# Two-layer token mixer with a top-2, sixteen-expert mixture-of-experts block

A Trainium2 kernel in raw Bass for eight cores, and a series of changes to it. Each change is traced through the code, then its result is given.

`Sched` records every operation with the SBUF cells and keys it reads and writes, gives it a token (an engine's index, or a DMA semaphore's value), and `emit` later turns those tokens into waits and increments. For each of two layers, three tiles pass through `mixer`, and then `moe` sorts token-expert pairs into blocks of 128 rows on DVE and PE, leaving the row indices in `idxg` and `idxs`, the gates in `gsl` and the expert table in `etab`. The blocks run in three lanes, each with its own `wg_l`, `wu_l` and `wd_l`; Pool reads `etab` into registers and loads an expert's weights only where the flag `cv` is 1. Per block, Pool gathers rows of `h2d`, PE runs the gate, up and down products, and Pool scatters the scaled rows with an accumulating DMA. `down` and `scatter` trail `gate_up` by one block.

## The inputs

The reference program's inputs, by name, type and shape, before any split over the cores:

~~~text
x: float32 [4, 4096, 2048]
mem: float32 [4, 256, 2048]
norm_mix: float32 [2, 2048]
norm_mem: float32 [2, 2048]
norm_ffn: float32 [2, 2048]
w_in: float32 [2, 2048, 10752]
v_gain: float32 [2, 8, 128]
w_spatial: float32 [2, 8, 128, 128]
b_spatial: float32 [2, 8, 128]
q_gain_b: float32 [2, 64]
k_gain_b: float32 [2, 64]
sinks: float32 [2, 16]
q_gain_c: float32 [2, 256]
k_gain_c: float32 [2, 256]
w_mem_kv: float32 [2, 2048, 2048]
w_branch: float32 [2, 3, 1024, 2048]
w_out: float32 [2, 2048, 2048]
w_router_group: float32 [2, 2048, 4]
b_router_group: float32 [2, 4]
w_router_expert: float32 [2, 2048, 16]
b_router_expert: float32 [2, 16]
w_gate_e: float32 [2, 16, 2048, 512]
w_up_e: float32 [2, 16, 2048, 512]
w_down_e: float32 [2, 16, 512, 2048]
~~~

## The kernel

This version passes the check below. Parts that the changes do not touch are left out, as marked.

~~~python
import numpy as np
import ml_dtypes
import concourse.bass as bass
import concourse.mybir as mybir
from concourse.bass_utils import run_bass_kernel_spmd
F32 = mybir.dt.float32
BF16 = mybir.dt.bfloat16
I32 = mybir.dt.int32
U32 = mybir.dt.uint32
AF = mybir.ActivationFunctionType
ALU = mybir.AluOpType
AX = mybir.AxisListType
ESZ = {F32: 4, BF16: 2, I32: 4, U32: 4}
D = 2048
NKC = 16
L = 2
IN_W = 10752
NB = 6
TT = NB * 128
HT = TT // 2
NT = 3
NBLK = NT * NB
TOK = NT * TT
EPS = 1e-6
NEG = -30000.0
NW = 4
NE = 16
LANES = 3
CELL = 32
class Sched:
    ENGS = ("pe", "act", "dve", "pool", "sp")
    MAXS = 128
    def __init__(self):
        self.ops = {e: [] for e in self.ENGS}
        self.src_id = {e: i for i, e in enumerate(self.ENGS)}
        self.src_name = list(self.ENGS)
        ncell = 262144 // CELL
        self.wsrc = np.full(ncell, -1, np.int32)
        self.wval = np.full(ncell, -1, np.int64)
        self.rd = np.full((self.MAXS, ncell), -1, np.int64)
        self.klast = {}
        self.kread = {}
        self.waited = {e: {} for e in self.ENGS}
        self.dma_val = {}
        self.signal = set()
        self.base = {}
        self.cache = {}
    def sid(self, name):
        if name not in self.src_id:
            self.src_id[name] = len(self.src_name)
            self.src_name.append(name)
        return self.src_id[name]
    def cells(self, ap):
        dims = tuple((int(a), int(b)) for a, b in ap.ap)
        key = (ap.tensor.name, str(ap.dtype), int(ap.offset), dims)
        c = self.cache.get(key)
        if c is not None:
            return c
        esz = ESZ[ap.dtype]
        base = self.base[ap.tensor.name]
        row = int(np.prod(ap.tensor.shape[1:]))
        off = int(ap.offset) % row
        free = [(s, n) for s, n in dims[1:] if n > 1 and s != 0]
        run = 1
        while free and free[-1][0] <= run:
            s, n = free.pop()
            run = (n - 1) * s + run
        starts = np.zeros(1, np.int64)
# ... lines 69 to 71 left out
        hi = (base + (off + starts + run) * esz - 1) // CELL
        span = int((hi - lo).max()) + 1
        c = lo[:, None] + np.arange(span)[None, :]
        c = np.unique(np.minimum(c, hi[:, None]))
        self.cache[key] = c
        return c
    def _need(self, eng, src, v, waits):
        if src == eng and eng == "pe":
            return
        if self.waited[eng].get(src, -1) >= v:
            return
        self.waited[eng][src] = v
        waits.append((src, v))
        if src in self.ENGS:
            self.signal.add((src, v))
    def op(self, eng, fn, r=(), w=(), dma=None, quiet=False):
        need = {}
        def want(src, v):
            if need.get(src, -1) < v:
                need[src] = v
        def last_writes(c):
            ws, wv = self.wsrc[c], self.wval[c]
            for s in np.unique(ws):
                if s >= 0:
                    want(self.src_name[s], int(wv[ws == s].max()))
        rc, wc, rk, wk = [], [], [], []
        for k in r:
            (rk if isinstance(k, (tuple, str)) else rc).append(k if isinstance(k, (tuple, str)) else self.cells(k))
        for k in w:
            (wk if isinstance(k, (tuple, str)) else wc).append(k if isinstance(k, (tuple, str)) else self.cells(k))
        for c in rc:
            last_writes(c)
        ns = len(self.src_name)
        for c in wc:
            last_writes(c)
# ... lines 107 to 109 left out
        for k in rk:
            t = self.klast.get(k)
            if t is not None:
                want(*t)
            if isinstance(k, tuple) and k[0] == "ps":
                for src, v in self.kread.get(k, {}).items():
                    if src != eng:
                        want(src, v)
        for k in wk:
            t = self.klast.get(k)
            if t is not None:
                want(*t)
            for src, v in self.kread.get(k, {}).items():
                want(src, v)
        idx = len(self.ops[eng])
        if dma is not None:
            prev = self.dma_val.get(dma, 0)
            if prev:
                want(dma, prev)
            tok = (dma, prev + 16)
            self.dma_val[dma] = prev + 16
        else:
            tok = (eng, idx)
        waits = []
        for src, v in need.items():
            self._need(eng, src, v, waits)
        self.ops[eng].append((fn, waits, dma))
        if quiet:
            return tok
        s = self.sid(tok[0])
        for c in rc:
            self.rd[s, c] = tok[1]
        for c in wc:
            self.wsrc[c] = s
            self.wval[c] = tok[1]
            self.rd[:, c] = -1
        for k in rk:
            self.kread.setdefault(k, {})[tok[0]] = tok[1]
        for k in wk:
            self.klast[k] = tok
            self.kread[k] = {}
        return tok
    def emit(self, nc, block, sems):
        sigval = {}
        for e in self.ENGS:
            c = 0
            for i in range(len(self.ops[e])):
                if (e, i) in self.signal:
                    c += 1
                    sigval[(e, i)] = c
        ENGS = self.ENGS
        def run(e, eng):
            for i, (fn, waits, dma) in enumerate(self.ops[e]):
                for (src, v) in waits:
                    if src in ENGS:
                        eng.wait_ge(sems[src], sigval[(src, v)])
                    else:
                        eng.wait_ge(sems[src], v)
                ins = fn(eng)
                if ins is None:
                    continue
                if dma is not None:
                    ins.then_inc(sems[dma], 16)
                elif (e, i) in self.signal:
                    ins.then_inc(sems[e], 1)
        @block.tensor
        def _(eng):
            run("pe", eng)
        @block.scalar
        def _(eng):
            run("act", eng)
        @block.vector
        def _(eng):
            run("dve", eng)
        @block.gpsimd
        def _(eng):
            run("pool", eng)
        @block.sync
        def _(eng):
            run("sp", eng)
def moe_blocks(ntok):
    n = (2 * ntok + NE * 127) // 128
    return (n + LANES - 1) // LANES * LANES
def build_program(sub=None):
    sub = sub or {}
    nlayers = sub.get("layers", L)
    nc = bass.Bass("TRN2", target_bir_lowering=False)
    S = Sched()
    def din(name, shape, dt=F32):
        return nc.dram_tensor(name, list(shape), dt, kind="ExternalInput").ap()
    x_in = din("x_in", [TOK, D])
    mem_in = din("mem_in", [256, D])
    norm_mix = din("norm_mix", [L, D])
# ... lines 203 to 216 left out
    w_rg = din("w_router_group", [L, D, 4])
    b_rg = din("b_router_group", [L, 4])
    w_re = din("w_router_expert", [L, D, 16])
    b_re = din("b_router_expert", [L, 16])
    w_gate_e = din("w_gate_e", [L, 16, D, 512])
    w_up_e = din("w_up_e", [L, 16, D, 512])
    w_down_e = din("w_down_e", [L, 16, 512, D])
    c_ident = din("c_ident", [128, 128])
    c_tril = din("c_tril", [128, 128])
    c_iota = din("c_iota", [128, 384])
    c_mb = din("c_mb", [4, 128, 128], BF16)
    out = nc.dram_tensor("out", [2048 + 128, D], F32, kind="ExternalOutput").ap()
    kvscr = nc.dram_tensor("kvscr", [L, 128, 4096], BF16, kind="Internal").ap()
    xd = nc.dram_tensor("xd", [TOK + 128, D], F32, kind="Internal").ap()
    h2d = nc.dram_tensor("h2d", [TOK, D], BF16, kind="Internal").ap()
    cur = [(nc.sbuf_base + 63) // 64 * 64]
    top = nc.sbuf_usable_end
    def at(name, shape, dt, addr):
        t = nc.alloc_sbuf_tensor_at(name, list(shape), dt, offset=addr)
        S.base[t.name] = addr
        return t
    def sb(name, shape, dt):
        n = int(np.prod(shape[1:])) * ESZ[dt]
        a = cur[0]
        cur[0] = (a + n + 31) // 32 * 32
        assert cur[0] <= top, (name, cur[0], top)
        return at(name, shape, dt, a)
    identf = sb("identf", [128, 128], F32)
    identb = sb("identb", [128, 128], BF16)
    onesb = sb("onesb", [128, 128], BF16)
    bdiag = sb("bdiag", [128, 128], BF16)
# ... lines 248 to 261 left out
    ssx = sb("ssx", [128, 8, 8], F32)
    mxv = sb("mxv", [128, NBLK, 8], F32)
    mxi = sb("mxi", [128, NBLK, 8], U32)
    gxi = sb("gxi", [128, 2, 8], U32)
    sumg = sb("sumg", [128, NBLK], F32)
    rt = sb("rt", [128, 2, 64], F32)
    NBM = max(moe_blocks(128 * 17), moe_blocks(128 * 16))
    idxg = sb("idxg", [128, NBM], I32)
    idxs = sb("idxs", [128, NBM], I32)
    gsl = sb("gsl", [128, NBM], F32)
    etab = sb("etab", [1, 2 * NBM], I32)
    A0 = (cur[0] + 63) // 64 * 64
    a = A0
# ... lines 275 to 289 left out
    AEND = a
# ... lines 291 to 295 left out
    kvc = at("kvc", [128, 4096], BF16, aK)
    xr = at("xr", [128, NB, D], F32, aX)
    LB = 49152
    wg_l = [at("wg%d" % i, [128, NKC, 512], BF16, A0 + i * LB) for i in range(LANES)]
    wu_l = [at("wu%d" % i, [128, NKC, 512], BF16, A0 + i * LB + 16384) for i in range(LANES)]
    wd_l = [at("wd%d" % i, [128, 4, D], BF16, A0 + i * LB + 32768) for i in range(LANES)]
    m = A0 + LANES * LB
    NHG = 4
    hg = [at("hg%d" % i, [128, D], BF16, m + i * 4096) for i in range(NHG)]
# ... lines 305 to 316 left out
    NP2 = 2 * 17
    m = A0 + LANES * LB
    U_ = at("U_", [128, NP2, 128], BF16, m)
    m += NP2 * 256
    RHS = at("RHS", [128, NP2, 5, NBM], BF16, m)
# ... lines 322 to 324 left out
    NTE = 17 * 16
# ... lines 326 to 346 left out
    ps = [nc.alloc_psum_tensor("ps%d" % i, [128, 512], F32) for i in range(8)]
    Y4 = Yr[:, :].rearrange("p (c t) -> p c t", t=TT)
    yA, yB, yC = Y4[:, 0:8], Y4[:, 8:16], Y4[:, 16:24]
    mT = Rr[:, :].rearrange("p (c t) -> p c t", t=TT)
    vn = Rr[:, 0:NB * 1024].rearrange("p (b c) -> p b c", c=1024)
    kn2 = Rr[:, 0:4 * 896].rearrange("p (k t) -> p k t", t=896)
    vb = Rr[:, 4 * 896:4 * 896 + 7 * 256].rearrange("p (s c) -> p s c", c=256)
    qbuf = Rr[:, 8 * TT:16 * TT].rearrange("p (c t) -> p c t", t=TT)
    kcT = kvc[:, 0:2048].rearrange("p (c m) -> p c m", m=256)
    vc = kvc[:, 2048:4096].rearrange("p (m c) -> p m c", c=1024)
    SCf = SCb[:, :].bitcast(F32)
    kvcf = kvc[:, :].bitcast(F32)
    io128 = iot[:, 0:128]
    io16 = iot[:, 0:16]
    pidx = iot[:, 128:129]
    io128x = iot[:, 130:130 + 18]
    def free_temps(i0, i1):
        for j in range(i0, i1):
            for nm in ("Pool_tmp_%d", "Pool_tmp_load_" + etab.name + "_%d"):
                try:
                    nc.free_register(bass.RegisterHandle(nm % j, mybir.EngineType.Pool))
                except (KeyError, ValueError, AssertionError):
                    pass
    bank_ctr = [0]
    def bank():
        i = bank_ctr[0] % 8
        bank_ctr[0] += 1
        return i
    dsem_ctr = [0]
    def dsem():
        i = dsem_ctr[0] % 8
        dsem_ctr[0] += 1
        return "d%d" % i
    def MM(b, out, lhsT, rhs, start, stop, **kw):
        return S.op("pe", lambda e: e.matmul(out, lhsT=lhsT, rhs=rhs, start=start, stop=stop, **kw), r=[lhsT, rhs], w=[("ps", b)])
    def TR(b, out, in_, ident):
        return S.op("pe", lambda e: e.transpose(out=out, in_=in_, identity=ident), r=[in_, ident], w=[("ps", b)])
    def pk(b):
        return [] if b is None else [("ps", b)]
    def ACTF(out, in_, func, b=None, scale=None, bias=None, accum=None):
        kw = {}
        rr = [] if b is not None else [in_]
        ww = [out]
        if scale is not None:
            kw["scale"] = scale
            if not isinstance(scale, float):
                rr.append(scale)
        if bias is not None:
            kw["bias"] = bias
            if not isinstance(bias, float):
                rr.append(bias)
        if accum is not None:
            kw["accum_out"] = accum
            ww.append(accum)
        return S.op("act", lambda e: e.activation(out=out, in_=in_, func=func, **kw), r=rr + pk(b), w=ww)
    def sbr(aps, b):
        return [x for x in aps if x.tensor.name[:2] != "ps"] + pk(b)
    def TT_(eng, out, in0, in1, op, b=None):
        return S.op(eng, lambda e: e.tensor_tensor(out=out, in0=in0, in1=in1, op=op), r=sbr([in0, in1], b), w=[out])
    def TS(eng, out, in0, s1, s2, op0, op1, b=None):
        rr = [in0] + [s for s in (s1, s2) if s is not None and not isinstance(s, float)]
        if op1 is None:
            return S.op(eng, lambda e: e.tensor_scalar(out=out, in0=in0, scalar1=s1, scalar2=None, op0=op0), r=sbr(rr, b), w=[out])
        return S.op(eng, lambda e: e.tensor_scalar(out=out, in0=in0, scalar1=s1, scalar2=s2, op0=op0, op1=op1), r=sbr(rr, b), w=[out])
    def STT(out, in0, scalar, in1, op0, op1, b=None):
        rr = [in0, in1] + ([] if isinstance(scalar, float) else [scalar])
        return S.op("dve", lambda e: e.scalar_tensor_tensor(out=out, in0=in0, scalar=scalar, in1=in1, op0=op0, op1=op1), r=sbr(rr, b), w=[out])
    def CP(eng, out, in_, b=None):
        if eng == "act":
            return S.op("act", lambda e: e.copy(out=out, in_=in_), r=sbr([in_], b), w=[out])
        return S.op(eng, lambda e: e.tensor_copy(out=out, in_=in_), r=sbr([in_], b), w=[out])
    def RECIP(out, in_, b=None):
        return S.op("dve", lambda e: e.reciprocal(out=out, in_=in_), r=sbr([in_], b), w=[out])
    def RED(out, in_, op):
        return S.op("dve", lambda e: e.tensor_reduce(out=out, in_=in_, axis=AX.X, op=op), r=[in_], w=[out])
    def MEMSET(ap, v):
        return S.op("dve", lambda e: e.memset(ap, v), w=[ap])
    def DMA(q, out, in_, r=(), w=(), sem=None, **kw):
        rr = list(r) + ([in_] if in_.tensor.name in S.base else [])
        ww = list(w) + ([out] if out.tensor.name in S.base else [])
        return S.op(q, lambda e: e.dma_start(out=out, in_=in_, **kw), rr, ww, dma=sem or dsem())
    def SCAN(out, d0, d1, init, op0, op1):
        return S.op("dve", lambda e: e.tensor_tensor_scan(out=out, data0=d0, data1=d1, initial=init, op0=op0, op1=op1), r=[d0, d1], w=[out])
    wctr = [0]
    class WUnit:
        def __init__(self, parts, kh):
            self.parts = parts
            self.kh = kh
        def row(self, k):
            return self.parts[k // self.kh][:, k % self.kh, :]
    def wslot():
        i = wctr[0] % NW
        wctr[0] += 1
        return i
    def wload(src_ap, kparts, cols):
        nparts = 1 if kparts * cols <= 4096 else 2
        kh = kparts // nparts
        parts = []
        for pi in range(nparts):
            i = wslot()
            view = wbuf[i][:, 0:kh * cols].rearrange("p (k c) -> p k c", c=cols)
            DMA("pool", view, src_ap[:, pi * kh:(pi + 1) * kh, :], sem="w%d" % i)
            parts.append(view)
        return WUnit(parts, kh)
    def w_in_unit(l, c0, cols=512):
        return w_in[l].rearrange("(kc p) n -> p kc n", p=128)[:, :, c0:c0 + cols]
    DMA("sp", identf[:, :], c_ident[:, :])
    DMA("sp", SCf[:, 0:128], c_tril[:, :])
    DMA("sp", iot[:, :], c_iota[:, :])
    DMA("sp", mbt[:, :, :], c_mb.rearrange("m k q -> k m q"))
    CP("dve", identb[:, :], identf[:, :])
    CP("dve", trib[:, :], iot[:, 256:384])
    MEMSET(onesb[:, :], 1.0)
    MEMSET(onesf[:, :], 1.0)
    MEMSET(bdiag[:, :], 0.0)
    MEMSET(bdiag[0:64, 0:64], 1.0)
    MEMSET(bdiag[64:128, 64:128], 1.0)
    for l in range(L):
        for hf in range(2):
            DMA("sp", gqb[hf * 64:(hf + 1) * 64, l:l + 1], q_gain_b[l].rearrange("(d o) -> d o", o=1))
            DMA("sp", gkb[hf * 64:(hf + 1) * 64, l:l + 1], k_gain_b[l].rearrange("(d o) -> d o", o=1))
            DMA("sp", esink[hf * 64:(hf + 1) * 64, l, :],
                sinks[l].rearrange("(c two) -> two c", two=2)[hf].partition_broadcast(64), allow_slow_non_contiguous=True)
        DMA("sp", gqc[:, l, :], q_gain_c[l].rearrange("(dc p) -> p dc", p=128), allow_slow_non_contiguous=True)
        DMA("sp", gkc[:, l, :], k_gain_c[l].rearrange("(dc p) -> p dc", p=128), allow_slow_non_contiguous=True)
    ACTF(esink[:, :, :], esink[:, :, :], AF.Exp)
    zrow = xr[:, 0, :]
    MEMSET(zrow, 0.0)
    DMA("sp", xd[0:128, :], zrow, w=[("xd", 0)])
    DMA("sp", xd[TOK:TOK + 128, :], zrow, w=["xacc"])
    DMA("sp", out[2048:2048 + 128, :], zrow, w=["xacc"])
    DMA("pool", h2d[0:128, :], zrow, w=[("h2", 0)], sem="h2z")
    wsp = SCf[:, 128:128 + 1024].rearrange("p (g s) -> p g s", s=128)
    for l in range(L):
        DMA("sp", wsp, w_spatial[l].rearrange("g t s -> t g s"))
        TT_("dve", wsp, wsp, SCf[:, 0:128].unsqueeze(1).to_broadcast([128, 8, 128]), ALU.mult)
        for g4 in range(2):
            b = bank()
            for j in range(4):
                TR(b, ps[b][:, j * 128:(j + 1) * 128], wsp[:, g4 * 4 + j, :], identf[:, :])
            CP("dve", WmT[:, l, g4 * 4:(g4 + 1) * 4, :], ps[b][:, :].rearrange("p (j t) -> p j t", t=128), b=b)
    grep = SCf[:, 0:2048]
    junkb = SCb[:, 4096:6144]
    hbs = [SCb[:, 6144 + i * 2048:6144 + (i + 1) * 2048] for i in range(2)]
    def norm_rows(xrow, i, hrow):
        s = ssx[:, i % 8, 0:1]
        ACTF(junkb, xrow, AF.Square, accum=s)
        ACTF(s, s, AF.Sqrt, scale=1.0 / D, bias=EPS)
        RECIP(s, s)
        STT(hrow, xrow, s, grep, ALU.mult, ALU.mult)
    def rows_to_T(hrow, dst):
        for k8 in range(2):
            b = bank()
            pb = ps[b][:, :].bitcast(BF16)
            for j in range(8):
                kc = k8 * 8 + j
                TR(b, pb[:, j * 128:(j + 1) * 128], hrow[:, kc * 128:(kc + 1) * 128], identb[:, :])
            CP("act" if k8 else "dve", dst(k8 * 8), pb.rearrange("p (j t) -> p j t", t=128), b=b)
    def norm_tile(src, gain, blks, srckeys=lambda blk: []):
        DMA("sp", grep, gain.partition_broadcast(128))
        for n, blk in enumerate(blks):
            DMA("sp", xr[:, blk, :], src(blk), r=srckeys(blk))
        for n, blk in enumerate(blks):
            norm_rows(xr[:, blk, :], n, hbs[n % 2])
            rows_to_T(hbs[n % 2], lambda k0, blk=blk: hT[:, k0:k0 + 8, blk * 128:(blk + 1) * 128])
    deferred = []
    def defer(fn, slots=()):
        deferred.append((fn, slots))
    def flush(keep=0):
        while len(deferred) > keep:
            deferred.pop(0)[0]()
    def fm_unit(wv, nchunks, ksz, rhsT, consumer, ranges):
        for c in range(nchunks):
            for hf in range(len(ranges)):
                st_, w_ = ranges[hf]
                b = bank()
                for k in range(ksz):
                    MM(b, ps[b][:, 0:w_], wv.row(k)[:, c * 128:(c + 1) * 128], rhsT[:, k, st_:st_ + w_], k == 0, k == ksz - 1)
                consumer(b, c, hf)
    def qk_norm_consumer(nsum, ones_ap, invd, gain_fn, dst_fn, hw, ranges):
        st = {}
        cnt = [0]
        def consumer(b, c, hf):
# ... lines 530 to 539 left out
            st.setdefault(hf, []).append((c, slot))
            if len(st[hf]) == nsum:
                group = st.pop(hf)
                def fin(group=group, hf=hf, w_=w_):
                    b2 = bank()
                    for j, (c_, s_) in enumerate(group):
                        MM(b2, ps[b2][:, 0:w_], ones_ap, SCb[:, s_ * hw: s_ * hw + w_], j == 0, j == len(group) - 1)
                    ro = 6 * hw + (group[0][1] % 2) * hw
                    rq = SCf[:, ro:ro + w_]
                    ACTF(rq, ps[b2][:, 0:w_], AF.Sqrt, b=b2, scale=invd, bias=EPS)
                    RECIP(rq, rq)
                    for (c_, s_) in group:
                        qr = SCf[:, 2 * hw + s_ * hw:2 * hw + s_ * hw + w_]
                        STT(dst_fn(c_, hf), qr, gain_fn(c_), rq, ALU.mult, ALU.mult)
# ... lines 554 to 556 left out
    def mem_prologue():
        for l in range(nlayers):
            norm_tile(lambda blk: mem_in[blk * 128:(blk + 1) * 128, :], norm_mem[l], [0, 1])
            wkv = w_mem_kv[l].rearrange("(kc p) n -> p kc n", p=128)
            for u in range(2):
                wv = wload(wkv[:, :, u * 512:(u + 1) * 512], NKC, 512)
# ... lines 563 to 575 left out
    def skips(l, ti):
        skf = (2 if l == L - 1 else 1) if ti == 0 else 0
        return skf, max(skf - 1, 0)
    def mixer(ti, l):
        skf, skk = skips(l, ti)
        FR = [(skf * 128, HT - skf * 128), (HT, HT)]
        KR = [(skk * 128, HT - skk * 128), (HT, HT)]
# ... lines 583 to 608 left out
        def u_cons(u):
            def cons(b, c, hf):
                st_, w_ = FR[hf]
                ACTF(yA[:, u * 4 + c, st_:st_ + w_], ps[b][:, 0:w_], AF.Gelu, b=b)
            return cons
# ... lines 614 to 658 left out
        PB = 6144
# ... lines 660 to 714 left out
                    def pvc(i=i, hc=hc, st_=st_, w_=w_):
                        bd = bank()
                        for mm in range(2):
                            MM(bd, ps[bd][:, 0:w_], onesb[:, :], Pm[i][mm][:, 0:w_], mm == 0, mm == 1)
                        RECIP(rdb[:, 0:w_], ps[bd][:, 0:w_], b=bd)
                        for dc in range(2):
                            b = bank()
                            for mm in range(2):
                                MM(b, ps[b][:, 0:w_], vc[:, mm, hc * 256 + dc * 128:hc * 256 + (dc + 1) * 128], Pm[i][mm][:, 0:w_],
                                   mm == 0, mm == 1)
                            TT_("dve", yC[:, 2 * hc + dc, st_:st_ + w_], ps[b][:, 0:w_], rdb[:, 0:w_], ALU.mult, b=b)
# ... lines 726 to 733 left out
        mstep = [0]
        def sg_ap(dcl, sl):
            return sgA[:, dcl, sl] if dcl < 2 else sgB[:, dcl - 2, sl]
        for d4 in range(4):
            for n in range(3):
                wgv = wload(w_in_unit(l, 4608 + n * D + d4 * 512), NKC, 512)
                def gcons(b_, c, hf):
                    st_, w_ = FR[hf]
                    ACTF(sg_ap(c, slice(st_, st_ + w_)), ps[b_][:, 0:w_], AF.Sigmoid, b=b_)
# ... lines 743 to 807 left out
    def moe(l):
# ... lines 809 to 811 left out
        LL = NBt // LANES
        n2 = 2 * nb
        def v2(i):
            return q_s[:, i, 0:n2].rearrange("p (c j) -> p c j", j=nb)
# ... lines 816 to 831 left out
        b = bank()
        MM(b, ps[b][:, 0:nb * 16], onesb[:, :], Abf, True, True)
        Tt = q_T[:, :, 0:nb]
        CP("dve", Tt, ps[b][:, 0:nb * 16].rearrange("p (j e) -> p e j", e=16), b=b)
        b = bank()
        MM(b, ps[b][:, 0:nb * 16], trib[:, :], Abf, True, True)
        If = q_I[:, :, 0:nb]
        rmask = q_E[:, :, :].rearrange("p a b -> p (a b)")[:, 0:16 * nb].rearrange("p (e j) -> p e j", j=nb)
        MEMSET(rmask, 1.0)
        MEMSET(rmask[:, :, 0:1], 0.0)
        for e in range(16):
            SCAN(q_I[:, e, 0:nb], rmask[:, e, :], q_T[:, e, 0:nb], 0.0, ALU.mult, ALU.add)
# ... lines 844 to 850 left out
        ones16 = q_s[:, 7, 0:16]
        MEMSET(ones16, 1.0)
        SCAN(bend, ones16, nblk, 0.0, ALU.mult, ALU.add)
        bst = q_s[:, 8, 0:16]
        TT_("dve", bst, bend, nblk, ALU.subtract)
        eb = q_E[0:1, 0:NBt, :]
        TT_("dve", eb, io128[0:1, 0:NBt].unsqueeze(2).to_broadcast([1, NBt, 16]),
            bend[0:1, :].unsqueeze(1).to_broadcast([1, NBt, 16]), ALU.is_ge)
        q_f = q_s[0:1, 9:12, :].rearrange("p a b -> p (a b)")
        ef = q_f[:, 0:NBt]
        RED(ef, eb, ALU.add)
        TS("dve", ef, ef, 15.0, None, ALU.min, None)
        cf = q_f[:, NBt:2 * NBt]
        MEMSET(cf, 1.0)
        TT_("dve", cf[:, 1:NBt], ef[:, 1:NBt], ef[:, 0:NBt - 1], ALU.not_equal)
        for ln in range(LANES):
            MEMSET(cf[:, ln * LL:ln * LL + 1], 1.0)
        CP("dve", etab[:, 0:NBt], ef)
        CP("dve", etab[:, NBM:NBM + NBt], cf)
        TT_("dve", If, If, Tt, ALU.subtract)
        TT_("dve", F, ps[b][:, 0:nb * 16].rearrange("p (j e) -> p j e", e=16), If.rearrange("p e j -> p j e"), ALU.add, b=b)
# ... lines 872 to 886 left out
        TS("dve", val[0].rearrange("p (c j) -> p c j", j=nb), pidx.unsqueeze(2).to_broadcast([128, 2, nb]), 1.0, None, ALU.add, None)
        CP("dve", val[1].rearrange("p (c j) -> p c j", j=nb), io128[:, g0:g0 + nb].unsqueeze(1).to_broadcast([128, 2, nb]))
        wfl = q_s[:, 1, 0:n2]
        t16 = q_s[:, 20:22, :].rearrange("p a b -> p (a b)").bitcast(BF16)
# ... lines 891 to 896 left out
        TT_("dve", val[4], r1, val[3], ALU.subtract)
        Uv, Vv = U_[:, 0:n2, :], Vm[:, 0:n2, 0:NBt]
        TT_("dve", Uv, io128.unsqueeze(1).to_broadcast([128, n2, 128]), pf_.unsqueeze(2).to_broadcast([128, n2, 128]), ALU.is_equal)
        TT_("dve", Vv, io128[:, 0:NBt].unsqueeze(1).to_broadcast([128, n2, NBt]), bf_.unsqueeze(2).to_broadcast([128, n2, NBt]), ALU.is_equal)
        for i in range(5):
            TT_("dve", RHS[:, 0:n2, i, 0:NBt], Vv, val[i].unsqueeze(2).to_broadcast([128, n2, NBt]), ALU.mult)
        b = bank()
        for n in range(n2):
            MM(b, ps[b][:, 0:5 * NBt], Uv[:, n, :], RHS[:, n, :, 0:NBt], n == 0, n == n2 - 1)
        pt = ps[b][:, 0:5 * NBt].rearrange("p (i b) -> p i b", b=NBt)
        tl = q_E[:, :, :].rearrange("p a b -> p (a b)")
        tlo, tok, pad, sc_ = (tl[:, i * NBM:i * NBM + NBt] for i in range(4))
        CP("dve", tlo, pt[:, 0, :], b=b)
        STT(tok, pt[:, 1, :], 128.0, tlo, ALU.mult, ALU.add, b=b)
        TS("dve", pad, tok, 0.0, None, ALU.is_equal, None)
        STT(tlo, tok, -1.0, pad, ALU.add, ALU.add)
        CP("dve", idxg[:, 0:NBt], tlo)
        shift = -256.0 if l == L - 1 else 0.0
        trash = 2048.0 if l == L - 1 else float(TOK)
        TS("dve", sc_, pad, pidx, None, ALU.mult, None)
        STT(sc_, pad, trash - shift, sc_, ALU.mult, ALU.add)
        STT(sc_, tlo, shift, sc_, ALU.add, ALU.add)
        CP("dve", idxs[:, 0:NBt], sc_)
        CP("dve", gsl[:, 0:NBt], pt[:, 2, :], b=b)
        TT_("dve", gsl[:, 0:NBt], gsl[:, 0:NBt], pt[:, 3, :], ALU.add, b=b)
        TT_("dve", gsl[:, 0:NBt], gsl[:, 0:NBt], pt[:, 4, :], ALU.add, b=b)
        dst = out if l == L - 1 else xd
        dkeys = ["xacc"] + [("xo" if l == L - 1 else "xd", g) for g in range(2 if l == L - 1 else 0, NBLK)]
        hkeys = [("h2", g) for g in range(NBLK)]
        def blk_of(s):
            return (s % LANES) * LL + s // LANES
        def gather(s):
            bb = blk_of(s)
            o = hg[s % NHG][:, :]
            ix = idxg[:, bb:bb + 1]
            S.op("pool", lambda e: e.indirect_dma_start(out=o, out_offset=None, in_=h2d[:, :],
                                                        in_offset=bass.IndirectOffsetOnAxis(ap=ix, axis=0)),
                 r=[ix] + hkeys, w=[o], dma="hg%d" % (s % NHG))
        regs = {}
        def weights(s):
            bb = blk_of(s)
            ln = s % LANES
            ev, cv = etab[0:1, bb:bb + 1], etab[0:1, NBM + bb:NBM + bb + 1]
            def ld(e):
                regs["id"] = nc.next_id()
                why = "the table is clamped to its range where it is made"
                regs["ev"] = nc.s_assert_within(e.value_load(ev), 0, 15, skip_runtime_bounds_check_because=why)
                regs["cv"] = nc.s_assert_within(e.value_load(cv), 0, 1, skip_runtime_bounds_check_because=why)
                return None
            S.op("pool", ld, r=[ev, cv], quiet=True)
            for nm, t, wsrc in (("g", wg_l[ln], w_gate_e), ("u", wu_l[ln], w_up_e), ("d", wd_l[ln], w_down_e)):
                o = t[:, :, :]
                def go(e, o=o, wsrc=wsrc):
                    i_ = wsrc[l, bass.ds(regs["ev"], 1)].rearrange("o (kc p) f -> p (o kc) f", p=128)
                    return e.dma_start(out=o, in_=i_, cond=regs["cv"])
                S.op("pool", go, r=[ev, cv], w=[o], dma="m%s%d" % (nm, ln))
            def done(e):
                free_temps(regs["id"], nc.next_id())
                return None
            S.op("pool", done, quiet=True)
        def trans(s):
            rows_to_T(hg[s % NHG][:, :], lambda k0: hTb[s % 2][:, k0:k0 + 8, :])
        def gate_up(s):
            ln = s % LANES
            ht = hTb[s % 2]
            bg, bu = bank(), bank()
            for k in range(NKC):
                MM(bg, ps[bg][:, :], ht[:, k, :], wg_l[ln][:, k, :], k == 0, k == NKC - 1)
            ACTF(sgm[0][:, :], ps[bg][:, :], AF.Silu, b=bg)
            for k in range(NKC):
                MM(bu, ps[bu][:, :], ht[:, k, :], wu_l[ln][:, k, :], k == 0, k == NKC - 1)
            TT_("dve", hid[s % 2][:, :], ps[bu][:, :], sgm[0][:, :], ALU.mult, b=bu)
        def hid_T(s):
            b = bank()
            pb = ps[b][:, :].bitcast(BF16)
            for j in range(4):
                TR(b, pb[:, j * 128:(j + 1) * 128], hid[s % 2][:, j * 128:(j + 1) * 128], identb[:, :])
            CP("act", hidT[s % 2][:, :, :], pb[:, 0:512].rearrange("p (j t) -> p j t", t=128), b=b)
        def down(s):
            ln = s % LANES
            bb = blk_of(s)
            gs = gsl[:, bb:bb + 1]
            for n in range(4):
                b = bank()
                for k in range(4):
                    MM(b, ps[b][:, :], hidT[s % 2][:, k, :], wd_l[ln][:, k, n * 512:(n + 1) * 512], k == 0, k == 3)
                o = ysb[s % 2][:, n * 512:(n + 1) * 512]
                if n % 2:
                    ACTF(o, ps[b][:, :], AF.Copy, b=b, scale=gs)
                else:
                    TS("dve", o, ps[b][:, :], gs, None, ALU.mult, None, b=b)
        def scatter(s):
            bb = blk_of(s)
            i_ = ysb[s % 2][:, :]
            ix = idxs[:, bb:bb + 1]
            S.op("pool", lambda e: e.indirect_dma_start(out=dst[:, :], out_offset=bass.IndirectOffsetOnAxis(ap=ix, axis=0),
                                                        in_=i_, in_offset=None, compute_op=ALU.add),
                 r=[ix, i_] + dkeys, w=["xacc"], dma="sc")
        for s in range(3):
            gather(s)
        for s in range(LANES):
            weights(s)
        trans(0)
        for s in range(NBt):
            if s + 3 < NBt:
                gather(s + 3)
            gate_up(s)
            if s:
                hid_T(s - 1)
            if s + 1 < NBt:
                trans(s + 1)
            if s:
                down(s - 1)
                if s + 2 < NBt and s > 0:
                    weights(s + 2)
                scatter(s - 1)
        hid_T(NBt - 1)
        down(NBt - 1)
        scatter(NBt - 1)
    mem_prologue()
    for l in range(nlayers):
        DMA("pool", wr[:, :, 16:20], w_rg[l].rearrange("(kc p) g -> p kc g", p=128), sem="wr", allow_slow_non_contiguous=True)
        DMA("pool", wr[:, :, 0:16], w_re[l].rearrange("(kc p) g -> p kc g", p=128), sem="wr", allow_slow_non_contiguous=True)
        DMA("sp", rb[:, 16:20], b_rg[l].partition_broadcast(128))
        DMA("sp", rb[:, 0:16], b_re[l].partition_broadcast(128))
        for ti in range(NT):
            mixer(ti, l)
        moe(l)
    fin = ["xacc"] + [("xo", g) for g in range(2, NBLK)]
    S.op("sp", lambda e: None, r=fin)
    names = list(Sched.ENGS) + [n for n in S.src_name if n not in Sched.ENGS]
    sems = {n: nc.alloc_semaphore("s_" + n) for n in names}
    with nc.Block() as block:
        S.emit(nc, block, sems)
    return nc
def _consts():
    ident = np.eye(128, dtype=np.float32)
    tril = np.tril(np.ones((128, 128), dtype=np.float32))
    j = np.arange(128)[:, None]
    i = np.arange(128)[None, :]
    cur = np.where(i >= j, 0.0, NEG).astype(np.float32)
    prev = np.where(i < j, 0.0, NEG).astype(np.float32)
    allm = np.full((128, 128), NEG, dtype=np.float32)
# ... lines 1040 to 1045 left out
WEIGHT_KEYS = ["norm_mix", "norm_mem", "norm_ffn", "w_in", "v_gain", "w_spatial", "b_spatial", "q_gain_b", "k_gain_b",
               "sinks", "q_gain_c", "k_gain_c", "w_mem_kv", "w_branch", "w_out", "w_router_group", "b_router_group",
               "w_router_expert", "b_router_expert", "w_gate_e", "w_up_e", "w_down_e"]
_NC_CACHE = {}
def _get_nc():
    if "nc" not in _NC_CACHE:
        _NC_CACHE["nc"] = build_program()
    return _NC_CACHE["nc"]
def _in_maps(xfull, inputs, n_cores=8):
    ident, tril, cur, prev, allm, iota = _consts()
    maps = []
    for c in range(n_cores):
        b, half = c // 2, c % 2
        xs = np.zeros((TOK, D), dtype=np.float32)
        if half == 0:
            xs[256:] = xfull[b, 0:2048]
            pm = allm
        else:
            xs[:] = xfull[b, 2048 - 256:4096]
            pm = prev
# ... lines 1066 to 1072 left out
def kernel(**inputs):
    inputs = {k: np.ascontiguousarray(np.asarray(v)) for k, v in inputs.items()}
    x = inputs["x"]
    nc = _get_nc()
    res = run_bass_kernel_spmd(nc, _in_maps(x, inputs), core_ids=list(range(8)))
    xn = np.empty_like(x)
    for c in range(8):
        b, half = c // 2, c % 2
        xn[b, half * 2048:(half + 1) * 2048] = res.results[c]["out"][:2048]
    return xn
~~~

## The check

Each version is built for the chip and then run in the instruction-level simulator with its race detector on. The run must end, and the outputs must be finite and agree with the reference within bounds. A version can fail by a data race (a PSUM bank conflict among them), a semaphore race, a deadlock, NaN or inf, wrong values, a read of memory that it has not written, or a refusal by the build. The simulator fills memory that was never written with NaN and refuses most reads of bytes that still belong to an earlier tile.

## Change 1, to the kernel above

~~~diff
--- before.py
+++ after.py
@@ -949,7 +949,7 @@
                 def go(e, o=o, wsrc=wsrc):
                     i_ = wsrc[l, bass.ds(regs["ev"], 1)].rearrange("o (kc p) f -> p (o kc) f", p=128)
                     return e.dma_start(out=o, in_=i_, cond=regs["cv"])
-                S.op("pool", go, r=[ev, cv], w=[o], dma="m%s%d" % (nm, ln))
+                S.op("pool", go, w=[o], dma="m%s%d" % (nm, ln))
             def done(e):
                 free_temps(regs["id"], nc.next_id())
                 return None
~~~

The weight-load DMAs in `weights` no longer list `ev` and `cv` as reads; only the quiet `ld` op still names them. Two things are to be checked: whether the next layer's writes to `etab` come after every `value_load` of the earlier table, and whether the waits attached to `ld` place the Pool queue's register loads after the writes that fill `etab`.

`CP("dve", etab[:, 0:NBt], ef)` and `CP("dve", etab[:, NBM:NBM + NBt], cf)` fill the table on DVE, and `ld` reads it on Pool. `ld` is quiet, so it leaves no entry in `rd`, and with `r=[ev, cv]` gone the `go` DMAs leave none either. The order comes through the data. The DMAs of block `s` use `regs["ev"]` and `regs["cv"]`, so they follow its register loads. The matmuls of `gate_up(s)` on `wu_l[ln]` wait for semaphore `mu%d`, and the `hid` product on DVE waits for those matmuls through `("ps", bu)`. VectorE's queue is strict FIFO, as the Trainium skill's PSUM page states, so layer 1's copies run behind the `hid` product of every layer 0 block, and so behind every `value_load`.

`op` computes the needs of `ld` before `if quiet`, and `emit` places waits ahead of `fn(eng)` even when it returns `None`. On Pool, `gather(0)` comes first and waits for `CP("dve", idxg[:, 0:NBt], tlo)`, which DVE runs after both `etab` copies. `_need` finds this later count already waited for, so the loads see the finished table.

Verdict: it passes the check.

Result: the version passed the check.

## Change 2, to the kernel above

~~~diff
--- before.py
+++ after.py
@@ -994,12 +994,14 @@
                  r=[ix, i_] + dkeys, w=["xacc"], dma="sc")
         for s in range(3):
             gather(s)
-        for s in range(LANES):
+        for s in range(2):
             weights(s)
         trans(0)
         for s in range(NBt):
             if s + 3 < NBt:
                 gather(s + 3)
+            if s + 2 < NBt:
+                weights(s + 2)
             gate_up(s)
             if s:
                 hid_T(s - 1)
@@ -1007,8 +1009,6 @@
                 trans(s + 1)
             if s:
                 down(s - 1)
-                if s + 2 < NBt and s > 0:
-                    weights(s + 2)
                 scatter(s - 1)
         hid_T(NBt - 1)
         down(NBt - 1)
~~~

Two blocks of expert weights are now preloaded instead of `LANES`, and `weights(s + 2)` moves from after `down(s - 1)` to before `gate_up(s)`. Two things are to be checked: whether `wd_l` of the lane being refilled still holds block `s - 1`'s weights when `down(s - 1)` reads it, and whether every block has exactly one `weights` call ahead of its `gate_up`.

`weights(s + 2)` fills lane `(s + 2) % 3`, which is lane `(s - 1) % 3`, the lane of the block whose `down` is still to come. In iteration `s = 1`, `weights(3)` is recorded with `w=[o]` on `wd_l[0]`, then `gate_up(1)`, `hid_T(0)` and `trans(2)`, and only then `down(0)`, which reads `wd_l[0]`. When the load is recorded, `down(0)` has not been, so the load cannot wait for it.

`down(0)` in turn asks `last_writes` for the cells of `wd_l[0]` and gets the newest `md0` token, that of block 3. PE waits for that load and multiplies block 0's `hidT` by block 3's weights. Inside a lane, `blk_of` makes successive blocks neighbours in the table, so `cv` is 1 wherever the expert changes there. At each such change, `down(s - 1)` uses the wrong expert's down projection.

The calls themselves are complete: blocks 0 and 1 are preloaded, and iteration `s` requests block `s + 2` once while it is below `NBt`, two iterations ahead of its `gate_up`. Every access is ordered and finite, so the fault appears as wrong values in `out`.

Verdict: it gives wrong values.

Result: the version gave wrong values.

~~~text
output 0 (4, 4096, 2048): relative error 2.066e-01 (under 2e-2 is asked for); farthest at (1, 3785, 322): -1.0302402973175049 for 2.244664192199707
~~~

## Change 3, to the kernel above

~~~diff
--- before.py
+++ after.py
@@ -229,6 +229,7 @@
     kvscr = nc.dram_tensor("kvscr", [L, 128, 4096], BF16, kind="Internal").ap()
     xd = nc.dram_tensor("xd", [TOK + 128, D], F32, kind="Internal").ap()
     h2d = nc.dram_tensor("h2d", [TOK, D], BF16, kind="Internal").ap()
+    wsc = nc.dram_tensor("wsc", [L, 3, NE, 128, 8192], BF16, kind="Internal").ap()
     cur = [(nc.sbuf_base + 63) // 64 * 64]
     top = nc.sbuf_usable_end
     def at(name, shape, dt, addr):
@@ -362,9 +363,9 @@
     io128x = iot[:, 130:130 + 18]
     def free_temps(i0, i1):
         for j in range(i0, i1):
-            for nm in ("Pool_tmp_%d", "Pool_tmp_load_" + etab.name + "_%d"):
+            for nm in ("SP_tmp_%d", "SP_tmp_load_" + etab.name + "_%d"):
                 try:
-                    nc.free_register(bass.RegisterHandle(nm % j, mybir.EngineType.Pool))
+                    nc.free_register(bass.RegisterHandle(nm % j, mybir.EngineType.SP))
                 except (KeyError, ValueError, AssertionError):
                     pass
     bank_ctr = [0]
@@ -427,7 +428,24 @@
         return S.op(q, lambda e: e.dma_start(out=out, in_=in_, **kw), rr, ww, dma=sem or dsem())
     def SCAN(out, d0, d1, init, op0, op1):
         return S.op("dve", lambda e: e.tensor_tensor_scan(out=out, data0=d0, data1=d1, initial=init, op0=op0, op1=op1), r=[d0, d1], w=[out])
+    def half_pieces(l):
+        for e in range(NE):
+            for i, wsrc in enumerate((w_gate_e, w_up_e, w_down_e)):
+                kn = 16 if i < 2 else 4
+                src = wsrc[l, e].rearrange("(kc p) f -> p kc f", p=128)
+                dst = wsc[l, i, e].rearrange("p (kc f) -> p kc f", kc=kn)
+                for h in range(2):
+                    sl = slice(h * kn // 2, (h + 1) * kn // 2)
+                    yield dst[:, sl], src[:, sl], ("wsc", l, i, e, h)
+    pieces = []
+    pctr = [0]
+    def convert(n):
+        for _ in range(min(n, len(pieces))):
+            dst, src, key = pieces.pop(0)
+            DMA("pool", dst, src, w=[key], sem="pc%d" % (pctr[0] % 6))
+            pctr[0] += 1
     wctr = [0]
+    cred = [0.0]
     class WUnit:
         def __init__(self, parts, kh):
             self.parts = parts
@@ -447,6 +465,10 @@
             view = wbuf[i][:, 0:kh * cols].rearrange("p (k c) -> p k c", c=cols)
             DMA("pool", view, src_ap[:, pi * kh:(pi + 1) * kh, :], sem="w%d" % i)
             parts.append(view)
+            cred[0] += 0.6
+            if cred[0] >= 1.0:
+                cred[0] -= 1.0
+                convert(1)
         return WUnit(parts, kh)
     def w_in_unit(l, c0, cols=512):
         return w_in[l].rearrange("(kc p) n -> p kc n", p=128)[:, :, c0:c0 + cols]
@@ -933,6 +955,7 @@
                                                         in_offset=bass.IndirectOffsetOnAxis(ap=ix, axis=0)),
                  r=[ix] + hkeys, w=[o], dma="hg%d" % (s % NHG))
         regs = {}
+        wkeys = [("wsc", l, i, e, h) for i in range(3) for e in range(NE) for h in range(2)]
         def weights(s):
             bb = blk_of(s)
             ln = s % LANES
@@ -943,17 +966,17 @@
                 regs["ev"] = nc.s_assert_within(e.value_load(ev), 0, 15, skip_runtime_bounds_check_because=why)
                 regs["cv"] = nc.s_assert_within(e.value_load(cv), 0, 1, skip_runtime_bounds_check_because=why)
                 return None
-            S.op("pool", ld, r=[ev, cv], quiet=True)
-            for nm, t, wsrc in (("g", wg_l[ln], w_gate_e), ("u", wu_l[ln], w_up_e), ("d", wd_l[ln], w_down_e)):
-                o = t[:, :, :]
-                def go(e, o=o, wsrc=wsrc):
-                    i_ = wsrc[l, bass.ds(regs["ev"], 1)].rearrange("o (kc p) f -> p (o kc) f", p=128)
+            S.op("sp", ld, r=[ev, cv], quiet=True)
+            for i, (nm, t) in enumerate((("g", wg_l[ln]), ("u", wu_l[ln]), ("d", wd_l[ln]))):
+                o = t[:, :, :].rearrange("p k f -> p (k f)")
+                def go(e, o=o, i=i):
+                    i_ = wsc[l, i, bass.ds(regs["ev"], 1)].rearrange("o p f -> p (o f)")
                     return e.dma_start(out=o, in_=i_, cond=regs["cv"])
-                S.op("pool", go, r=[ev, cv], w=[o], dma="m%s%d" % (nm, ln))
+                S.op("sp", go, r=[ev, cv] + wkeys, w=[o], dma="m%s%d" % (nm, ln))
             def done(e):
                 free_temps(regs["id"], nc.next_id())
                 return None
-            S.op("pool", done, quiet=True)
+            S.op("sp", done, quiet=True)
         def trans(s):
             rows_to_T(hg[s % NHG][:, :], lambda k0: hTb[s % 2][:, k0:k0 + 8, :])
         def gate_up(s):
~~~

Expert weights are now loaded on the SP queue from a new BF16 DRAM tensor `wsc`, and `wload` calls `convert` to write that tensor from `pieces`. Two things are to be checked: whether every region of `wsc` that `weights` can read is written before `moe` reads it, and whether `free_temps` releases the registers that `value_load` takes on SP.

`pieces` starts as `pieces = []`, and the diff defines the generator `half_pieces(l)` without calling it to fill that list. `wload` adds 0.6 to `cred` for each part and calls `convert(1)` at 1.0. There, `range(min(n, len(pieces)))` is `range(min(1, 0))`, so the body with its `DMA("pool", dst, src, w=[key], ...)` never runs. No piece reaches `wsc`, and no `("wsc", l, i, e, h)` key enters `klast`.

`weights` passes 96 such keys in `wkeys`. For each one `self.klast.get(k)` is `None`, so these keys add no wait and nothing makes the load wait for `wsc` to be written. `cf` is set to 1.0 at the first block of each lane, so `cv` is 1 for block 0, and the `go` DMA on SP copies `wsc[0, 0, ev]` into `wg_l[0]`. Those DRAM bytes have never been written, and the simulator holds NaN there, so the load moves nothing but NaN.

The registers are handled consistently: `ld` and `done` both sit on SP, and `free_temps` uses the `SP_` prefix with `mybir.EngineType.SP`. The run breaks at the first load from `wsc`.

Verdict: it produces NaN or inf.

Result: the version produced NaN or inf.

~~~text
NonfiniteError: wsc has 1048576 nan elements, 100%
~~~

## Change 4, to the kernel above

~~~diff
--- before.py
+++ after.py
@@ -953,7 +953,7 @@
             def done(e):
                 free_temps(regs["id"], nc.next_id())
                 return None
-            S.op("pool", done, quiet=True)
+            S.op("pool", done)
         def trans(s):
             rows_to_T(hg[s % NHG][:, :], lambda k0: hTb[s % 2][:, k0:k0 + 8, :])
         def gate_up(s):
@@ -994,7 +994,7 @@
                  r=[ix, i_] + dkeys, w=["xacc"], dma="sc")
         for s in range(3):
             gather(s)
-        for s in range(LANES):
+        for s in range(2):
             weights(s)
         trans(0)
         for s in range(NBt):
~~~

The `done` op loses `quiet=True`, and the preload before the block loop calls `weights` for two blocks instead of `LANES`. Two things are to be checked: whether every block `s`, block 2 included, has its weights requested before `gate_up(s)` reads its lane, and whether no op ever waits on the token of `done`, whose function returns no instruction.

`weights` is called at two places. The preload now runs for `s` in `range(2)`, which covers blocks 0 and 1. The loop calls `weights(s + 2)` under `if s:` and `s > 0`, so its first call is at `s = 1`, for block 3, and it goes on with 4, 5 and upward. Iteration 0 requests nothing, and block 2 falls between the two places.

Block 2 belongs to lane 2. Before `gate_up(2)`, the calls have reached blocks 0, 1 and 3, which are lanes 0, 1 and 0. The first call for lane 2 is `weights(5)`, in iteration 3. So the matmul of `gate_up(2)` with `wg_l[ln][:, k, :]` reads `wg_l[2]` at `A0 + 2 * LB` before any load has filled it. The range from `A0` is shared with buffers of other phases, so those bytes still belong to an earlier buffer.

`done` has empty `r` and `w`, so `op` has no cell or key under which to store its token. No operation can want it, and `self.signal` never contains it. The refused read of `wg_l[2]` in layer 0 ends the run.

Verdict: it reads memory that it has not written, or goes out of bounds.

Result: the version read memory that it had not written, or went out of bounds.

~~~text
RuntimeError: Attempt to read data for sbuf tensor wg2_83 (id: 46) accessed memory that's potentially conflicting with
  - Yr_77 (line 235, 
~~~

## Change 5, to the kernel above

~~~diff
--- before.py
+++ after.py
@@ -229,6 +229,7 @@
     kvscr = nc.dram_tensor("kvscr", [L, 128, 4096], BF16, kind="Internal").ap()
     xd = nc.dram_tensor("xd", [TOK + 128, D], F32, kind="Internal").ap()
     h2d = nc.dram_tensor("h2d", [TOK, D], BF16, kind="Internal").ap()
+    wsc = nc.dram_tensor("wsc", [L, 3, NE, 128, 8192], BF16, kind="Internal").ap()
     cur = [(nc.sbuf_base + 63) // 64 * 64]
     top = nc.sbuf_usable_end
     def at(name, shape, dt, addr):
@@ -427,7 +428,24 @@
         return S.op(q, lambda e: e.dma_start(out=out, in_=in_, **kw), rr, ww, dma=sem or dsem())
     def SCAN(out, d0, d1, init, op0, op1):
         return S.op("dve", lambda e: e.tensor_tensor_scan(out=out, data0=d0, data1=d1, initial=init, op0=op0, op1=op1), r=[d0, d1], w=[out])
+    def half_pieces(l):
+        for e in range(NE):
+            for i, wsrc in enumerate((w_gate_e, w_up_e, w_down_e)):
+                kn = 16 if i < 2 else 4
+                src = wsrc[l, e].rearrange("(kc p) f -> p kc f", p=128)
+                dst = wsc[l, i, e].rearrange("p (kc f) -> p kc f", kc=kn)
+                for h in range(2):
+                    sl = slice(h * kn // 2, (h + 1) * kn // 2)
+                    yield dst[:, sl], src[:, sl], ("wsc", l, i, e, h)
+    pieces = []
+    pctr = [0]
+    def convert(n):
+        for _ in range(min(n, len(pieces))):
+            dst, src, key = pieces.pop(0)
+            DMA("pool", dst, src, w=[key], sem="pc%d" % (pctr[0] % 6))
+            pctr[0] += 1
     wctr = [0]
+    cred = [0.0]
     class WUnit:
         def __init__(self, parts, kh):
             self.parts = parts
@@ -1019,8 +1037,10 @@
         DMA("pool", wr[:, :, 0:16], w_re[l].rearrange("(kc p) g -> p kc g", p=128), sem="wr", allow_slow_non_contiguous=True)
         DMA("sp", rb[:, 16:20], b_rg[l].partition_broadcast(128))
         DMA("sp", rb[:, 0:16], b_re[l].partition_broadcast(128))
+        pieces.extend(half_pieces(l))
         for ti in range(NT):
             mixer(ti, l)
+        convert(len(pieces))
         moe(l)
     fin = ["xacc"] + [("xo", g) for g in range(2, NBLK)]
     S.op("sp", lambda e: None, r=fin)
~~~

A DRAM tensor `wsc` is added, and before each `moe(l)` the Pool queue copies that layer's expert weights into it in BF16 halves, while `weights` keeps its old source. Two things are to be checked: whether the `dst` and `src` views from `half_pieces` agree in shape and stay in bounds, and whether each reuse of a `pc` semaphore waits for its previous DMA.

For gate and up, `wsrc[l, e]` is `[2048, 512]` and becomes `[128, 16, 512]`; the 8192 columns of `wsc[l, i, e]` split with `kc=16` into the same shape. For down, `[512, 2048]` becomes `[128, 4, 2048]`, and `kc=4` gives 2048 columns each, again equal. `sl` is 0 to 8 and 8 to 16, or 0 to 2 and 2 to 4, so each half holds 4096 elements per partition and stays in bounds. The copy casts F32 to BF16, which the Trainium skill's DMA page allows only from GpSimd, and these are issued on `"pool"`.

A layer has 16 × 3 × 2 = 96 pieces, and `convert(len(pieces))` pops them all. With `pctr[0] % 6`, each `pc` semaphore serves 16 pieces per layer. Before each reuse, `op` takes `prev = self.dma_val.get(dma, 0)` and wants it, so Pool waits for the full earlier value and one DMA at a time uses a semaphore. Source and target are both in DRAM and each key is written once, so no SBUF cell is touched. `weights` reads `w_gate_e`, `w_up_e` and `w_down_e` as it did, so the result is untouched.

Verdict: it passes the check.

Result: the version passed the check.

## Change 6, on top of change 5

~~~diff
--- before.py
+++ after.py
@@ -363,9 +363,9 @@
     io128x = iot[:, 130:130 + 18]
     def free_temps(i0, i1):
         for j in range(i0, i1):
-            for nm in ("Pool_tmp_%d", "Pool_tmp_load_" + etab.name + "_%d"):
+            for nm in ("SP_tmp_%d", "SP_tmp_load_" + etab.name + "_%d"):
                 try:
-                    nc.free_register(bass.RegisterHandle(nm % j, mybir.EngineType.Pool))
+                    nc.free_register(bass.RegisterHandle(nm % j, mybir.EngineType.SP))
                 except (KeyError, ValueError, AssertionError):
                     pass
     bank_ctr = [0]
@@ -951,6 +951,7 @@
                                                         in_offset=bass.IndirectOffsetOnAxis(ap=ix, axis=0)),
                  r=[ix] + hkeys, w=[o], dma="hg%d" % (s % NHG))
         regs = {}
+        wkeys = [("wsc", l, i, e, h) for i in range(3) for e in range(NE) for h in range(2)]
         def weights(s):
             bb = blk_of(s)
             ln = s % LANES
@@ -961,17 +962,17 @@
                 regs["ev"] = nc.s_assert_within(e.value_load(ev), 0, 15, skip_runtime_bounds_check_because=why)
                 regs["cv"] = nc.s_assert_within(e.value_load(cv), 0, 1, skip_runtime_bounds_check_because=why)
                 return None
-            S.op("pool", ld, r=[ev, cv], quiet=True)
-            for nm, t, wsrc in (("g", wg_l[ln], w_gate_e), ("u", wu_l[ln], w_up_e), ("d", wd_l[ln], w_down_e)):
-                o = t[:, :, :]
-                def go(e, o=o, wsrc=wsrc):
-                    i_ = wsrc[l, bass.ds(regs["ev"], 1)].rearrange("o (kc p) f -> p (o kc) f", p=128)
+            S.op("sp", ld, r=[ev, cv], quiet=True)
+            for i, (nm, t) in enumerate((("g", wg_l[ln]), ("u", wu_l[ln]), ("d", wd_l[ln]))):
+                o = t[:, :, :].rearrange("p k f -> p (k f)")
+                def go(e, o=o, i=i):
+                    i_ = wsc[l, i, bass.ds(regs["ev"], 1)].rearrange("o p f -> p (o f)")
                     return e.dma_start(out=o, in_=i_, cond=regs["cv"])
-                S.op("pool", go, r=[ev, cv], w=[o], dma="m%s%d" % (nm, ln))
+                S.op("sp", go, r=[ev, cv] + wkeys, w=[o], dma="m%s%d" % (nm, ln))
             def done(e):
                 free_temps(regs["id"], nc.next_id())
                 return None
-            S.op("pool", done, quiet=True)
+            S.op("sp", done, quiet=True)
         def trans(s):
             rows_to_T(hg[s % NHG][:, :], lambda k0: hTb[s % 2][:, k0:k0 + 8, :])
         def gate_up(s):
~~~

The expert-weight loads move from Pool to SP and read the BF16 copies in `wsc` instead of the original weights, with `wkeys` as added reads. Two things are to be checked: whether the waits from `wkeys` cover every `convert` DMA of that layer across the `pc` semaphores, and whether `free_temps` matches the names of the registers that `value_load` takes on SP.

`convert` records each piece under its key `("wsc", l, i, e, h)`, and `wkeys` lists the same 3 × 16 × 2 = 96 keys of layer `l`. For each key, `op` wants the token in `klast`, and `want` keeps the greatest value per semaphore. Each of the six `pc` semaphores carries 16 pieces per layer, so the first `go` waits for 256 on all six in layer 0 and for 512 in layer 1. Each reuse of a `pc` semaphore waits for its previous value, so one DMA is in flight per semaphore and the full count means all its pieces have landed. The loads then move `[128, 8192]` BF16 in the `p (kc f)` order in which the halves were stored. With equal dtypes there is no cast, so SP may issue them.

`ld`, three `go` and `done` are appended together to SP's list, so `emit` runs them consecutively and the ids between `regs["id"]` and `nc.next_id()` enclose that call's temporaries. `value_load` is called on the SP engine, and `free_temps` uses the `SP_` prefix, `etab.name` and `mybir.EngineType.SP`, so the registers are returned after each block.

Verdict: it passes the check.

Result: the version passed the check.

## Change 7, on top of change 6

~~~diff
--- before.py
+++ after.py
@@ -465,6 +465,10 @@
             view = wbuf[i][:, 0:kh * cols].rearrange("p (k c) -> p k c", c=cols)
             DMA("pool", view, src_ap[:, pi * kh:(pi + 1) * kh, :], sem="w%d" % i)
             parts.append(view)
+            cred[0] += 0.6
+            if cred[0] >= 1.0:
+                cred[0] -= 1.0
+                convert(1)
         return WUnit(parts, kh)
     def w_in_unit(l, c0, cols=512):
         return w_in[l].rearrange("(kc p) n -> p kc n", p=128)[:, :, c0:c0 + cols]
~~~

Each `wload` part now adds 0.6 to `cred`, and one pending piece is converted on the Pool queue whenever the credit reaches 1.0. Two things are to be checked: whether all pieces of layer `l` are issued, under the keys in `wkeys`, before `moe(l)` reads `wsc`, and whether the interleaved `pc` DMAs leave the `w` semaphores and the `wbuf` slot order intact.

`pieces.extend(half_pieces(l))` runs ahead of the three `mixer` calls and puts 96 pieces in the list, each with its own key. Calls from `wload` then pop one at a time from the front, and `convert(len(pieces))` before `moe(l)` issues whatever remains. The number is 96 per layer however the credit falls, and every key of `wkeys` is in `klast` when `weights` is recorded. `pctr` still goes round six semaphores, 16 pieces each per layer. During `mem_prologue` the list is empty, so `min(1, 0)` makes the call do nothing.

`convert` touches neither `wctr` nor `wbuf`. It runs after `parts.append(view)`, and the next part still takes its slot from `wslot()`, so parts and slots pair up in the same order. The `w%d` and `pc%d` semaphores have separate entries in `dma_val`, and each DMA increments only its own. A piece reads and writes DRAM tensors outside `S.base`, under a fresh key, so the only wait that `op` records for it on Pool is for an earlier piece on its own semaphore. That DMA is already issued, so no circle of waits can form.

Verdict: it passes the check.

Result: the version passed the check.
